# A change to a kernel

A Trainium2 kernel in Tile. Each change is traced through the code before it is run; then its result is given, and at the end why.

## The reference

~~~python
import math
import jax, jax.numpy as jnp
from jax import lax
import numpy as np
D_MODEL = 1024
BATCH = 1
SEQ = 1024
DEPTH = 2
N_META = 16
CHUNK = 64
N_PAD = (-N_META) % CHUNK
DN_HEADS = 4
DN_HEAD_DIM = 128
DN_WIDTH = DN_HEADS * DN_HEAD_DIM
SC_GROUPS = 4
SC_WIDTH = D_MODEL - DN_WIDTH
MIX_WIDTH = DN_WIDTH + SC_WIDTH
DN_CONV = 3
SC_CONV = 3
D_FF = ((-(-8 * D_MODEL // 3) + 255) // 256) * 256
RMS_EPS = 1e-6
L2_EPS = 1e-6
IN_SIZES = (3 * DN_WIDTH, DN_WIDTH, 2 * DN_HEADS, 2 * DN_HEADS, SC_WIDTH, SC_WIDTH, SC_WIDTH)
IN_WIDTH = 4 * DN_WIDTH + 4 * DN_HEADS + 3 * SC_WIDTH
kernel_name = "hymba_gdn_shortconv_encoder"
def rmsnorm(x, w):
    xf = x.astype(jnp.float32)
    y = xf * lax.rsqrt(jnp.mean(xf * xf, axis=-1, keepdims=True) + RMS_EPS)
    return (y * w.astype(jnp.float32)).astype(x.dtype)
def l2norm(x):
    xf = x.astype(jnp.float32)
    return xf * lax.rsqrt(jnp.sum(xf * xf, axis=-1, keepdims=True) + L2_EPS)
def depthwise_conv_centred(x, w):
    K, C = w.shape
    return lax.conv_general_dilated(
        x, w.astype(x.dtype)[:, None, :], window_strides=(1,),
        padding=[(K // 2, K // 2)], dimension_numbers=('NWC', 'WIO', 'NWC'),
        feature_group_count=C)
def chunk_gated_delta_rule(q, k, v, g, beta):
    Bsz, T, H, Dk = q.shape
    Dv = v.shape[-1]
    N = T // CHUNK
    def to_chunks(t):
        return jnp.swapaxes(t.reshape((Bsz, N, CHUNK) + t.shape[2:]), 2, 3)
    q = to_chunks(q) * (Dk ** -0.5)
    k = to_chunks(k)
    v = to_chunks(v)
    g = to_chunks(g)
    beta = to_chunks(beta)
    G = jnp.cumsum(g, axis=-1)
    incl = jnp.tril(jnp.ones((CHUNK, CHUNK), dtype=bool))
    strict = jnp.tril(jnp.ones((CHUNK, CHUNK), dtype=bool), -1)
    decay_mat = jnp.exp(jnp.where(incl, G[..., :, None] - G[..., None, :], -jnp.inf))
    kb = k * beta[..., None]
    vb = v * beta[..., None]
    M = jnp.where(strict, jnp.einsum('bnhid,bnhjd->bnhij', kb, k) * decay_mat, 0.0)
    A = M + jnp.eye(CHUNK, dtype=M.dtype)
    u = lax.linalg.triangular_solve(A, vb, left_side=True, lower=True, unit_diagonal=True)
    w = lax.linalg.triangular_solve(A, kb * jnp.exp(G)[..., None], left_side=True, lower=True,
                                    unit_diagonal=True)
    attn = jnp.einsum('bnhid,bnhjd->bnhij', q, k) * decay_mat
    q_dec = q * jnp.exp(G)[..., None]
    k_dec = k * jnp.exp(G[..., -1:] - G)[..., None]
    g_last = jnp.exp(G[..., -1])
    def step(S, inp):
        u_c, w_c, qd_c, kd_c, a_c, gl_c = inp
        v_new = u_c - jnp.einsum('bhcd,bhde->bhce', w_c, S)
        o = jnp.einsum('bhcd,bhde->bhce', qd_c, S) + jnp.einsum('bhij,bhje->bhie', a_c, v_new)
        S = S * gl_c[..., None, None] + jnp.einsum('bhcd,bhce->bhde', kd_c, v_new)
        return S, o
    S0 = jnp.zeros((Bsz, H, Dk, Dv), jnp.float32)
    xs = tuple(jnp.moveaxis(t, 1, 0) for t in (u, w, q_dec, k_dec, attn, g_last))
    _, o = lax.scan(step, S0, xs)
    o = jnp.transpose(o, (1, 0, 3, 2, 4))
    return o.reshape(Bsz, T, H, Dv)
def hybrid_mixer(h, w_in, conv_qkv_w, a_log, dt_bias, dn_norm_w, sc_conv_w, w_out):
    Bsz, L, _ = h.shape
    proj = h @ w_in.astype(h.dtype)
    idx = list(np.cumsum(IN_SIZES)[:-1])
    qkv, z, b_raw, a_raw, sc_b, sc_c, sc_h = jnp.split(proj, idx, axis=-1)
    qkv = jax.nn.silu(depthwise_conv_centred(qkv, conv_qkv_w))
    q, k, v = jnp.split(qkv, 3, axis=-1)
    q = l2norm(q.reshape(Bsz, L, DN_HEADS, DN_HEAD_DIM))
    k = l2norm(k.reshape(Bsz, L, DN_HEADS, DN_HEAD_DIM))
    v = v.reshape(Bsz, L, DN_HEADS, DN_HEAD_DIM).astype(jnp.float32)
    beta = jax.nn.sigmoid(b_raw.astype(jnp.float32)).reshape(Bsz, L, 2, DN_HEADS)
    g = -jnp.exp(a_log.astype(jnp.float32)) * jax.nn.softplus(
        a_raw.astype(jnp.float32).reshape(Bsz, L, 2, DN_HEADS) + dt_bias.astype(jnp.float32))
    def lpad(t):
        return jnp.pad(t, ((0, 0), (N_PAD, 0)) + ((0, 0),) * (t.ndim - 2))
    def flip(t):
        return jnp.flip(t, axis=1)
    qp, kp, vp, gp, bp = lpad(q), lpad(k), lpad(v), lpad(g), lpad(beta)
    o_fwd = chunk_gated_delta_rule(qp, kp, vp, gp[:, :, 0], bp[:, :, 0])
    o_bwd = flip(chunk_gated_delta_rule(flip(qp), flip(kp), flip(vp),
                                        flip(gp[:, :, 1]), flip(bp[:, :, 1])))
    o = (o_fwd + o_bwd)[:, N_PAD:]
    o = o * lax.rsqrt(jnp.mean(o * o, axis=-1, keepdims=True) + RMS_EPS)
    zf = z.astype(jnp.float32).reshape(Bsz, L, DN_HEADS, DN_HEAD_DIM)
    o = (o * dn_norm_w.astype(jnp.float32) * jax.nn.silu(zf)).reshape(Bsz, L, DN_WIDTH)
    o = o.astype(h.dtype)
    y_sc = sc_b * depthwise_conv_centred(sc_c * sc_h, sc_conv_w)
    mix = jnp.concatenate([o, y_sc], axis=-1)
    return mix @ w_out.astype(h.dtype)
def swiglu(h, w_gate_up, w_down):
    gate, up = jnp.split(h @ w_gate_up.astype(h.dtype), 2, axis=-1)
    return (jax.nn.silu(gate) * up) @ w_down.astype(h.dtype)
def setup_inputs(seed: int = 0) -> dict:
    key = jax.random.key(seed)
    ks = jax.random.split(key, 16)
    f32 = jnp.float32
    x = jax.random.normal(ks[0], (BATCH, SEQ, D_MODEL), f32)
    meta_tokens = jax.random.normal(ks[1], (N_META, D_MODEL), f32)
    norm1_w = 1.0 + 0.01 * jax.random.normal(ks[2], (DEPTH, D_MODEL), f32)
    w_in = jax.random.normal(ks[3], (DEPTH, D_MODEL, IN_WIDTH), f32) * D_MODEL ** -0.5
    conv_qkv_w = jax.random.normal(ks[4], (DEPTH, DN_CONV, 3 * DN_WIDTH), f32) * DN_CONV ** -0.5
    a_log = jnp.log(jax.random.uniform(ks[5], (DEPTH, 2, DN_HEADS), f32, minval=1.0, maxval=16.0))
    dt = jnp.exp(jax.random.uniform(ks[6], (DEPTH, 2, DN_HEADS), f32,
                                    minval=math.log(1e-3), maxval=math.log(1e-1)))
    dt_bias = dt + jnp.log(-jnp.expm1(-dt))
    dn_norm_w = 1.0 + 0.01 * jax.random.normal(ks[7], (DEPTH, DN_HEAD_DIM), f32)
    sc_conv_w = jax.random.normal(ks[8], (DEPTH, SC_CONV, SC_WIDTH), f32) * SC_CONV ** -0.5
    w_out = jax.random.normal(ks[9], (DEPTH, MIX_WIDTH, D_MODEL), f32) * MIX_WIDTH ** -0.5
    norm2_w = 1.0 + 0.01 * jax.random.normal(ks[10], (DEPTH, D_MODEL), f32)
    w_gate_up = jax.random.normal(ks[11], (DEPTH, D_MODEL, 2 * D_FF), f32) * D_MODEL ** -0.5
    w_down = jax.random.normal(ks[12], (DEPTH, D_FF, D_MODEL), f32) * D_FF ** -0.5
    final_norm_w = 1.0 + 0.01 * jax.random.normal(ks[13], (D_MODEL,), f32)
    return {"x": x, "meta_tokens": meta_tokens, "norm1_w": norm1_w, "w_in": w_in,
            "conv_qkv_w": conv_qkv_w, "a_log": a_log, "dt_bias": dt_bias,
            "dn_norm_w": dn_norm_w, "sc_conv_w": sc_conv_w, "w_out": w_out,
            "norm2_w": norm2_w, "w_gate_up": w_gate_up, "w_down": w_down,
            "final_norm_w": final_norm_w}
def reference(x, meta_tokens, norm1_w, w_in, conv_qkv_w, a_log, dt_bias, dn_norm_w,
              sc_conv_w, w_out, norm2_w, w_gate_up, w_down, final_norm_w):
    Bsz = x.shape[0]
    meta = jnp.broadcast_to(meta_tokens.astype(x.dtype)[None], (Bsz, N_META, D_MODEL))
    h = jnp.concatenate([meta, x], axis=1)
    for l in range(DEPTH):
        h = h + hybrid_mixer(rmsnorm(h, norm1_w[l]), w_in[l], conv_qkv_w[l], a_log[l],
                             dt_bias[l], dn_norm_w[l], sc_conv_w[l], w_out[l])
        h = h + swiglu(rmsnorm(h, norm2_w[l]), w_gate_up[l], w_down[l])
    h = rmsnorm(h, final_norm_w)
    return h[:, N_META:]
_drawn_inputs = setup_inputs
def setup_inputs(seed=0):
    import zlib
    import numpy as np
    out = dict(_drawn_inputs(seed))
    spreads = {}
    factors = {'meta_tokens': 2.865,
     'norm1_w': 3.116,
     'dn_norm_w': 8.0,
     'norm2_w': 6.153,
     'final_norm_w': 5.486}
    for name, (base, spread) in spreads.items():
        noise = np.random.default_rng([zlib.crc32(name.encode()), seed]).standard_normal(out[name].shape)
        drawn = base * np.exp(spread * noise) if base else spread * noise
        out[name] = __import__('jax').numpy.asarray(drawn.astype(out[name].dtype))
    for name, factor in factors.items():
        out[name] = (out[name] * factor).astype(out[name].dtype)
    return out
~~~

## The kernel

This version passes the check below. Parts that the changes do not touch are left out, as marked.

~~~python
from contextlib import ExitStack
import concourse.bass as bass
import concourse.tile as tile
from concourse import mybir
from concourse._compat import with_exitstack
F32 = mybir.dt.float32
F32R = mybir.dt.float32r
BF16 = mybir.dt.bfloat16
AF = mybir.ActivationFunctionType
ALU = mybir.AluOpType
DEPTH = 2
D = 1024
KT = 8
NMETA = 16
L = 1040
H = 4
HD = 128
FT = 22
# ... lines 19 to 25 left out
P_W = 2 * P_L + 8
FULL = [(0, 348), (348, 694), (694, 1040)]
TAIL = [(16, 528), (528, 1040)]
LATE = [(14, 356), (356, 698), (698, 1040)]
NP = FT // 2
BLOCKS = (3, 3, 3, 2)
@with_exitstack
def trunk(ctx: ExitStack, tc: tile.TileContext, xT, w_in, w_ba, w_out, w_gu, w_dn,
          par_d, alog_d, dtb_d, cst_d, eye_d, out):
    nc = tc.nc
    sb = ctx.enter_context(tc.tile_pool(name="sb", bufs=1))
    wp = ctx.enter_context(tc.tile_pool(name="wp", bufs=3))
    dram = ctx.enter_context(tc.tile_pool(name="dram", bufs=1, space=bass.MemoryType.DRAM))
    psp = ctx.enter_context(tc.tile_pool(name="psp", bufs=2, space=bass.MemoryType.PSUM))
    cnt = [0]
    def nm(p):
        cnt[0] += 1
        return f"{p}_{cnt[0]}"
    def big(tag, dt=F32):
        return sb.tile([128, 4, L], dt, tag=tag, name=nm(tag))
    def row(tag, dt=F32, bufs=1):
        return sb.tile([128, L], dt, tag=tag, bufs=bufs, name=nm(tag))
    def t2k(tag):
        return sb.tile([128, 4, 128], F32, tag="ck2", bufs=5, name=nm(tag))
    def c4k(tag="c"):
        return sb.tile([128, L], F32, tag="c", bufs=2, name=nm(tag))
    def bank(tag):
        return psp.tile([128, 512], F32, tag=tag, bufs={"acc": 3, "a": 1, "f": 2, "b": 2}[tag], name=nm("p" + tag))
    def pa():
        return bank("a")
    turn = [0]
    def pacc():
        return bank("acc")
    def pwide():
        turn[0] += 1
        return bank(("acc", "f", "acc", "f", "acc")[turn[0] % 5])
    def pfirst():
        turn[0] += 1
        return bank(("f", "f", "acc")[turn[0] % 3])
    dep = mybir.DependencyInfo(mybir.DependencyClass.Sync, mybir.DependencyReason.DATA)
    def after(ins, prev):
        if prev is not None:
            tc.add_manual_dep(ins.ins, prev.ins.name, dep, reason="order")
        return ins
    def at_prio(p):
        tc.cur_priority = p
    mm = nc.tensor.matmul
    act = nc.scalar.activation
    tt = nc.vector.tensor_tensor
    stt = nc.vector.scalar_tensor_tensor
    ts = nc.vector.tensor_scalar
    ptt = nc.gpsimd.tensor_tensor
    dma = nc.sync.dma_start
    adma = nc.scalar.dma_start
    qdma = nc.gpsimd.dma_start
    par = sb.tile([128, P_W], F32, name="par")
    dma(par, par_d)
    ones = sb.tile([128, 128], F32, name="ones")
    nc.vector.memset(ones, 1.0)
    epsc = sb.tile([128, 1], F32, name="epsc")
    act(out=epsc, in_=ones[:, 0:1], func=AF.Copy, scale=EPS)
    spin = bank("a")
# ... lines 88 to 94 stand in the diff
        if raw is None:
            raw = wp.tile([128, WK, 128], F32, tag="raw", bufs=2, name=nm("raw"))
        dma(raw[:, 0:kk, :], src)
        lastw[0] = act(out=hi, in_=raw[:, 0:kk, :], func=AF.Copy)
        lastw[1] = tt(out=lo, in0=raw[:, 0:kk, :], in1=hi.bitcast(F32), op=ALU.subtract)
    def wload(src, nk):
        res = []
        step = min(nk, WK)
        for k0 in range(0, nk, step):
            kk = min(step, nk - k0)
            hi = wp.tile([128, WK, 128], F32R, tag="whi", name=nm("whi"))
            lo = wp.tile([128, WK, 128], F32R, tag="wlo", name=nm("wlo"))
            wsplit(src[:, k0:k0 + kk, :], hi[:, 0:kk, :], lo[:, 0:kk, :])
            for k in range(kk):
                res.append((hi[:, k, :], lo[:, k, :]))
        return res
    def dense_by_halves(ws, xs, chunks, evac, tags):
        banks = [bank(t) for t in tags]
        K = len(xs)
        for a in range(0, K, K // 2):
            for ps, (n0, n1) in zip(banks, chunks):
                for k in range(a, a + K // 2):
                    (wh, wl), (xh, xl) = ws[k], xs[k]
                    mm(ps[:, :n1 - n0], wh, xh[:, n0:n1], start=(k == 0), stop=False)
                    mm(ps[:, :n1 - n0], wh, xl[:, n0:n1], start=False, stop=False)
# ... lines 120 to 126 stand in the diff
    def dense(ws, xs, chunks, evac, pool=None):
        for (n0, n1) in chunks:
            n = n1 - n0
            ps = (pool or pacc)()
            K = len(xs)
            here = tc.cur_priority
            if mmp[0] is not None:
                at_prio(mmp[0])
            for k in range(K):
                (wh, wl), (xh, xl) = ws[k], xs[k]
                mm(ps[:, :n], wh, xh[:, n0:n1], start=(k == 0), stop=False)
                mm(ps[:, :n], wh, xl[:, n0:n1], start=False, stop=False)
                mm(ps[:, :n], wl, xh[:, n0:n1], start=False, stop=(k == K - 1))
            if mmp[0] is not None:
                mmp[0] = tc.cur_priority
                at_prio(here)
            here = tc.cur_priority
            if evp[0] is not None:
                at_prio(evp[0])
            evac(ps[:, :n], n0, n1)
# ... lines 147 to 153 stand in the diff
    def split_scaled(h, wcol, xh, xl):
        act(out=xh, in_=h, func=AF.Copy, scale=wcol)
        return stt(out=xl, in0=h, scalar=wcol, in1=xh.bitcast(F32), op0=ALU.mult, op1=ALU.subtract)
    def add_sq(h, ss, first, add=nc.vector.tensor_tensor, dve=False, prev=None):
        if first:
            after(act(out=ss, in_=h, func=AF.Square), prev)
        else:
            sq = c4k("sq")[:, 0:h.shape[1]]
            if dve:
                after(tt(out=sq, in0=h, in1=h, op=ALU.mult), prev)
            else:
                after(act(out=sq, in_=h, func=AF.Square), prev)
            add(out=ss, in0=ss, in1=sq, op=ALU.add)
    cols = {}
    spread = [None]
    def final_scale(parts):
        nt = sum(t.shape[1] for t in parts[0]) // 128
        ps = bank("a")
        for j in range(nt):
            for i, ts_ in enumerate(parts):
                t = ts_[j // 2][:, 128 * (j % 2):128 * (j % 2) + 128]
                mm(ps[:, j:j + 1], t, ones[:, 0:1], start=(i == 0), stop=(i == len(parts) - 1))
        r = sb.tile([128, 4], F32, tag="st", bufs=2, name=nm("rt"))[:, 0:nt]
        act(out=r, in_=ps[:, 0:nt], func=AF.Sqrt, scale=1.0 / D, bias=cols["eps"])
        nc.vector.reciprocal(out=r, in_=r)
        dg = t2k("dg")[:, 0:nt, :]
        spread[0] = tt(out=dg, in0=ident.unsqueeze(1).to_broadcast([128, nt, 128]), in1=r.unsqueeze(2).to_broadcast([128, nt, 128]), op=ALU.mult)
        bc = bank("b")
        for j in range(nt):
            mm(bc[:, 128 * j:128 * j + 128], ones, dg[:, j, :], start=True, stop=True)
        return bc[:, 0:128 * nt]
    def finish_bc(ss, n0, n1, dst, ps=None):
        e = (n1 - n0) // 4
        sums = ps is None
        ps = bank("a") if sums else ps
        for j in range(4 if sums else 0):
            mm(ps[32 * j:32 * j + 32, 0:e], ones[:, 0:32], ss[:, n0 + e * j:n0 + e * j + e], start=True, stop=True, skip_group_check=True)
        r = c4k("r")[:, 0:e]
        act(out=r, in_=ps[:, 0:e], func=AF.Sqrt, scale=1.0 / D, bias=cols["eps"])
        nc.vector.reciprocal(out=r, in_=r)
        dma(dst[:, 0:e], r.rearrange("(a b) c -> a b c", b=32)[:, 0, :])
        if 4 * e == L:
            dma(ss[:, n0:n1], dst.rearrange("a e -> (a e)").partition_broadcast(128))
        else:
            dma(ss[:, n0:n1].rearrange("p (a e) -> p a e", a=4), dst[:, 0:e].partition_broadcast(128))
    S = [(("a0", "a1", "a2"), "a3"), (("b0", "b1", "b2"), "b3")]
    def new_x(tags):
        (t0, t1, t2), r = tags
        A, B, C = big(t0, F32R), big(t1, F32R), big(t2, F32R)
        R = [row(r, F32R, 3) for _ in range(3)] + [row(r + "f", F32R)]
        return [(A[:, k, :], B[:, k, :]) for k in range(4)] + [(C[:, k, :], R[k]) for k in range(4)]
    x = new_x(S[0])
    h0 = [big(S[1][0][0]), big(S[1][0][1])]
    ss = row("rstd")
    hv = [h0[m // 4][:, m % 4, :] for m in range(KT)]
    lasts = []
    pre = {}
    for m in range(KT):
        cs = FULL if m == 0 else [(0, L)]
        for (n0, n1) in cs:
            dma(hv[m][:, n0:n1], xT[m][:, n0:n1])
            if n0 == 0 and m == 0:
                pre[4] = wload(w_in[0, 4], KT)
# ... lines 217 to 231 left out
    jobs.extend([None, lambda: first_sums(0), lambda: first_sums(4)])
# ... lines 233 to 252 left out
    for l in range(DEPTH):
# ... lines 254 to 275 left out
        def conv(src, dst, wc, prev=None, a=0):
            b = a + 2 if a else 0
            after(act(out=dst[:, b:L], in_=src[:, b:L], func=AF.Copy, scale=pcol(wc + 1)), prev)
# ... lines 279 to 319 left out
            for d in range(2):
                tt(out=sv[0][:, 36 * d:36 * d + 36].rearrange("p (c h) -> p c h", c=9), in0=psv[:, :, 1, 4 * d:4 * d + 4],
                   in1=dtb[:, l, 4 * d:4 * d + 4].unsqueeze(1).to_broadcast([128, 9, 4]), op=ALU.add)
                ts(out=sv[0][:, 72 + 36 * d:108 + 36 * d].rearrange("p (c h) -> p c h", c=9), in0=psv[:, :, 0, 4 * d:4 * d + 4], scalar1=-1.0, scalar2=None, op0=ALU.mult)
            act(out=sv[1], in_=sv[0], func=AF.Abs)
            act(out=sv[1], in_=sv[1], func=AF.Exp, scale=-1.0)
            ts(out=sv[2], in0=sv[1], scalar1=2.0, scalar2=None, op0=ALU.add)
            nc.vector.reciprocal(out=sv[2], in_=sv[2])
            tt(out=sv[1], in0=sv[1], in1=sv[2], op=ALU.mult)
            tt(out=sv[2], in0=sv[1], in1=sv[1], op=ALU.mult)
            ts(out=sv[3], in0=sv[2], scalar1=1.0 / 17.0, scalar2=None, op0=ALU.mult)
            for q in (15, 13, 11, 9, 7, 5, 3):
                stt(out=sv[3], in0=sv[3], scalar=1.0 / q, in1=sv[2], op0=ALU.add, op1=ALU.mult)
            stt(out=sv[3], in0=sv[3], scalar=1.0, in1=sv[1], op0=ALU.add, op1=ALU.mult)
            ts(out=sv[0], in0=sv[0], scalar1=0.0, scalar2=None, op0=ALU.max)
            stt(out=sv[0], in0=sv[3], scalar=2.0, in1=sv[0], op0=ALU.mult, op1=ALU.add)
            nA = scr[:, 600:608]
            act(out=nA, in_=alog[:, l, :], func=AF.Exp)
            ts(out=nA, in0=nA, scalar1=-1.0, scalar2=None, op0=ALU.mult)
            for d in range(2):
                tt(out=g[:, d], in0=sv[0][:, 36 * d:36 * d + 36].rearrange("p (c h) -> p c h", c=9),
                   in1=nA[:, 4 * d:4 * d + 4].unsqueeze(1).to_broadcast([128, 9, 4]), op=ALU.mult)
                ts(out=g[:, d, 0, :], in0=g[:, d, 0, :], scalar1=mask16, scalar2=None, op0=ALU.mult)
            psG = bank("b")
            for d in range(2):
                mm(psG[:, 36 * d:36 * d + 36], (utri, ltri)[d], fl(g)[:, 36 * d:36 * d + 36], start=True, stop=True)
            mm(psG[:, 72:144], ones, fl(g), start=True, stop=True)
            ts(out=fl(negG), in0=psG[:, 0:72], scalar1=-1.0, scalar2=None, op0=ALU.mult)
            psT = bank("b")
            nc.tensor.transpose(psT[0:72, 0:128], fl(negG), ident)
            grows = gt[0:72, 2, 0:128]
            nc.vector.tensor_copy(grows, psT[0:72, 0:128])
            dma(gd, grows)
            tt(out=fl(nGb), in0=fl(negG), in1=sv[0][:, 72:144], op=ALU.subtract)
            act(out=fl(negE), in_=psG[:, 0:72], func=AF.Exp)
            ts(out=fl(negE), in0=fl(negE), scalar1=-1.0, scalar2=None, op0=ALU.mult)
            tt(out=fl(bkd), in0=psG[:, 72:144], in1=fl(nGb), op=ALU.add)
            act(out=fl(bkd), in_=fl(bkd), func=AF.Exp)
            act(out=fl(gl), in_=psG[:, 72:144], func=AF.Exp)
            return g, negG, nGb, negE, gl, bkd
        kq = {"q": big(Y[0][1]), "k": big(Y[0][0])}
        QT, KTt = kq["q"], kq["k"]
        if last:
            nc.gpsimd.memset(QT[:, :, 0:16], 0.0)
        def normalise(dst, l2, r):
            r4 = row(Y[1] + "f")[:, 0:260]
            act(out=r4, in_=l2[:, 0:260], func=AF.Sqrt, scale=1.0, bias=epsc)
            nc.vector.reciprocal(out=r4, in_=r4)
            for h in range(H):
                qdma(rnd[r + h].rearrange("(a c) -> a c", a=4), r4.rearrange("(a b) c -> a b c", b=32)[:, h, :])
            for h in range(H):
                bc = c4k("bc")
                qdma(bc, rnd[r + h].partition_broadcast(128))
                tt(out=dst[:, h, :], in0=dst[:, h, :], in1=bc, op=ALU.mult)
        B = [slice(32 * b, 32 * b + 32) for b in range(4)]
        def to_tokens(src, half, col, q, prev=None):
            s0 = 16 + 512 * half
            kt = t2k("kt").rearrange("p a b -> p (a b)")
            after(nc.vector.transpose(out=kt, in_=src[:, s0:s0 + 512]), prev)
            for a in range(4):
                q(vkd[1 + 4 * half:5 + 4 * half, :, col[0], col[1] + 32 * a:col[1] + 32 * a + 32].rearrange("c (b i) j -> i (c b) j", i=32),
                  kt[B[a]].rearrange("i (t j) -> i t j", j=32))
# ... lines 382 to 392 stand in the diff
        dtd = dram.tile([9, 2, 128, 512], F32, name=nm("dtd"))
        Pd, Pv = [], []
        Z0 = P0
        def span(c):
            return (16, 0) if c == 0 else (128, 16 + 128 * (c - 1))
        ptm = []
        def chunk_p(c):
            if not Pd:
                Pd.extend(sb.tile([128, 4 * L], F32, tag=f"P{d}", name=nm("P")) for d in range(2))
                Pv.extend(p[:, 0:4096].rearrange("p (q i) -> p q i", i=128) for p in Pd)
                p_ = sb.tile([128, 4 * L], F32, tag=Y[0][2], name=nm("ptm"))
                ptm.extend(p_[:, 512 * i:512 * i + 512].rearrange("p (h i) -> p h i", h=4) for i in range(8))
            n, s0 = span(c)
            kk = bank("b").rearrange("p (h i) -> p h i", h=4)
            for h in range(H):
                mm(kk[0:n, h, 0:n], KTt[:, h, s0:s0 + n], KTt[:, h, s0:s0 + n], start=True, stop=True)
            for d in (dirs0 if c == 0 else (0, 1)):
                gr = ptm[(2 * c + d) % 8]
                qdma(gr[0:n, :, 0:n], gd[36 * d + 4 * c:36 * d + 4 * c + 4, 0:n].partition_broadcast(n))
                tt(out=gr[0:n, :, 0:n], in0=gr[0:n, :, 0:n], in1=off[0:n, d, 0:n].unsqueeze(1).to_broadcast([n, 4, n]), op=ALU.add)
                for h in range(H):
                    act(out=gr[0:n, h, 0:n], in_=gr[0:n, h, 0:n], func=AF.Exp, scale=-1.0, bias=nGb[0:n, d, c, h:h + 1])
                adma(dtd[c, d].rearrange("p (h i) -> p h i", h=4)[0:n, :, 0:n], gr[0:n, :, 0:n])
                dst = P0[d] if c == 0 else Pv[d][:, 4 * c - 4:4 * c, :]
                tt(out=dst, in0=kk[0:n, :, 0:n], in1=gr[0:n, :, 0:n], op=ALU.mult)
            if c == 8:
                mrow = row(Y[1] + "f")
                for d in dirs0:
                    meta(d, mrow[32 * d:32 * d + 4, 0:768].rearrange("p (w a b) -> p w a b", w=3, a=16))
        def meta(d, mt):
            Wm, Zm, Tm = (mt[:, i] for i in range(3))
            qdma(m0d[d, 0].rearrange("h j i -> j h i"), P0[d])
            qdma(Wm, m0d[d, 0])
            qdma(Zm, eye_d[0:4, :, :][:, 0:16, 0:16])
            for s in (range(15, 0, -1) if d == 0 else range(0, 15)):
                r0, r1, a0, a1 = (0, s, s, 16) if d == 0 else (s + 1, 16, 0, s + 1)
                sh = [4, r1 - r0, a1 - a0]
                ptt(out=Tm[:, r0:r1, a0:a1], in0=Wm[:, r0:r1, s:s + 1].to_broadcast(sh), in1=Zm[:, s:s + 1, a0:a1].to_broadcast(sh), op=ALU.mult)
                ptt(out=Zm[:, r0:r1, a0:a1], in0=Zm[:, r0:r1, a0:a1], in1=Tm[:, r0:r1, a0:a1], op=ALU.subtract)
            qdma(m0d[d, 1], Zm)
            qdma(P0[d], m0d[d, 1].rearrange("h j i -> j h i"))
        def chunk_a(c):
            n, s0 = span(c)
            qk = bank("b").rearrange("p (h i) -> p h i", h=4)
            low(lambda: [mm(qk[0:n, h, 0:n], KTt[:, h, s0:s0 + n], QT[:, h, s0:s0 + n], start=True, stop=True) for h in range(H)])
            if c > 0:
                raw = t2k("qk")
                act(out=raw, in_=qk, func=AF.Copy)
                dma(qkd[c], raw.rearrange("p a b -> p (a b)"))
                return
            for d in dirs0:
                dt_ = t2k("dt")
                adma(dt_[0:n, :, 0:n], dtd[c, d].rearrange("p (h i) -> p h i", h=4)[0:n, :, 0:n])
                tt(out=at0[d], in0=qk[0:n, :, 0:n], in1=dt_[0:n, :, 0:n], op=ALU.mult)
        tmp0 = []
        subs = {}
        Tm = None
        def sub_start():
            nonlocal Tm
            tmp0.append(big(Y[0][2]))
            Tm = sb.tile([128, 2, 128], F32, tag="off", name=nm("Tm")).rearrange("p a b -> p (a b)")
            v = [tmp0[0][:, i, 0:1024] for i in range(4)]
            for d in range(2):
# ... lines 456 to 461 left out
                subs[d] = W, Xi
        def substitute(d):
            W, Xi = subs[d]
            prev = subs.get("end")
            for j in (range(0, 31) if d == 0 else range(31, 0, -1)):
# ... lines 467 to 469 left out
                after(tt(out=t, in0=W[:, i0:i1, j:j + 1].to_broadcast(sh), in1=Xi[:, j:j + 1, a0:a1].to_broadcast(sh), op=ALU.mult), prev)
                prev = None
                subs["end"] = tt(out=Xi[:, i0:i1, a0:a1], in0=Xi[:, i0:i1, a0:a1], in1=t, op=ALU.subtract)
        def invert(d):
            P_ = Pv[d]
            W, Xi = subs[d]
# ... lines 476 to 478 left out
            nc.vector.transpose(out=XB.rearrange("p q c -> p c q"), in_=Xi.rearrange("p i c -> p c i"))
            nc.vector.transpose(out=ZB.rearrange("p q i -> p i q"), in_=Xi)
            for b in range(4):
                act(out=P_[B[b], :, B[b]], in_=ZB[B[b]], func=AF.Copy)
            pairs = [(0, 1), (2, 3)] if d == 0 else [(3, 2), (1, 0)]
            QS = tmp[:, 2, 0:1024].rearrange("p (q c) -> p q c", q=32)
            X64 = tmp[:, 0:2, :].rearrange("p a b -> p (a b)")[:, 0:2048].rearrange("p (q c) -> p q c", q=32)
            halves = [slice(0, 16), slice(16, 32)]
            def fb(c):
                return bank("fb"[d]).rearrange("p (q c) -> p q c", c=c)
            def first():
                for qs in halves:
                    ps = fb(32)
                    low(lambda: [mm(ps[B[s], q - qs.start, :], P_[B[f], q, B[s]], XB[B[f], q, :], start=True, stop=True, skip_group_check=True)
                                 for q in range(qs.start, qs.stop) for (f, s) in pairs])
                    for (f, s) in pairs:
                        act(out=QS[B[s], qs, :], in_=ps[B[s]], func=AF.Copy, scale=-1.0)
            def second():
                for qs in halves:
                    ps = fb(32)
                    low(lambda: [mm(ps[B[f], q - qs.start, :], QS[B[s], q, :], P_[B[s], q, B[s]], start=True, stop=True, skip_group_check=True)
                                 for q in range(qs.start, qs.stop) for (f, s) in pairs])
                    for (f, s) in pairs:
                        act(out=P_[B[f], qs, B[s]], in_=ps[B[f]], func=AF.Copy)
            def third():
                f, s = pairs[0]
                fo, so = 32 * (f % 2), 32 * (s % 2)
                for qs in halves:
                    ps = fb(32)
                    low(lambda: [mm(ps[B[s], q - qs.start, :], P_[B[s], q, B[s]], QS[B[s], q, :], start=True, stop=True) for q in range(qs.start, qs.stop)])
                    act(out=X64[B[s], qs, fo:fo + 32], in_=ps[B[s]], func=AF.Copy)
                    nc.vector.tensor_copy(X64[B[f], qs, fo:fo + 32], XB[B[f], qs, :])
                    nc.vector.tensor_copy(X64[B[s], qs, so:so + 32], XB[B[s], qs, :])
                    nc.vector.memset(X64[B[f], qs, so:so + 32], 0.0)
            F_, S_ = (slice(0, 64), slice(64, 128)) if d == 0 else (slice(64, 128), slice(0, 64))
            def merges(a, b):
                pa_, pb_ = (fb(64) if q is not None else None for q in (a, b))
                def products():
                    for q in range(8):
                        if a is not None:
                            mm(pa_[S_, q, :], P_[F_, 8 * a + q, S_], X64[F_, 8 * a + q, :], start=True, stop=True)
                        if b is not None:
                            mm(pb_[F_, q, :], X64[S_, 8 * b + q, :], P_[S_, 8 * b + q, S_], start=True, stop=True)
                low(products)
                if a is not None:
                    act(out=X64[S_, 8 * a:8 * a + 8, :], in_=pa_[S_], func=AF.Copy, scale=-1.0)
                if b is not None:
                    act(out=P_[F_, 8 * b:8 * b + 8, S_], in_=pb_[F_], func=AF.Copy)
            steps = [(0, None), (1, 0), (2, 1), (3, 2), (None, 3)]
            return [first, second, third] + [lambda a=a, b=b: merges(a, b) for a, b in steps]
        l2s = {}
        def sums(which, q, sq_):
            if which not in l2s:
                l2s[which] = bank("f")
            for j, (n0, n1) in enumerate([(260 * j, 260 * j + 260) for j in range(4)]):
                mm(l2s[which][32 * j:32 * j + 32, :n1 - n0], sel[:, 3 - q:35 - q], sq_[:, n0:n1], start=(q == 0), stop=(q == 3), skip_group_check=True)
            if q == 3 and which == "k":
                normalise(KTt, l2s["k"], 4)
            elif q == 3:
                query_lengths(l2s["q"])
        def query_lengths(l2):
            r4 = t2k("r4").rearrange("p a b -> p (a b)")[:, 0:260]
            nc.vector.tensor_copy(r4, l2[:, 0:260])
            for h in range(H):
                qdma(rnd[h].rearrange("(a c) -> a c", a=4), r4.rearrange("(a b) c -> a b c", b=32)[:, h, :])
            rows = t2k("rows").rearrange("p a b -> p (a b)")[0:36, 0:128]
            for h in range(H):
                qdma(rows[9 * h:9 * h + 1, 0:16], rnd[h:h + 1, 0:16])
                qdma(rows[9 * h + 1:9 * h + 9, :], rnd[h, 16:L].rearrange("(c p) -> c p", p=128))
            def turn():
                ps = pa()
                low(lambda: nc.tensor.transpose(ps[:, 0:36], rows, ident[0:36, 0:36]))
                ts(out=g[:, 0].rearrange("p c h -> p h c"), in0=ps[:, 0:36].rearrange("p (h c) -> p h c", h=4), scalar1=HD * EPS, scalar2=HD * EPS * EPS, op0=ALU.mult, op1=ALU.add)
            jobs.append(turn)
        def lengths(which, q, row_, buf):
            b = 16 if last and which == "q" else 0
            act(out=row_[:, b:L], in_=row_[:, b:L], func=AF.Silu)
            act(out=buf, in_=row_, func=AF.Square)
            jobs.append(lambda: sums(which, q, buf))
        seq = (4, 5, 6, 7, 0, 1, 2, 3)
        for pos, i in enumerate(seq):
            hh = pos % 4
            if pos == 2:
                gate_weights()
                evp[0] = base - 60000
            t = trow()
            late = pos < (2, 1)[l]
            if l > 0 and pos == 0:
                dense_by_halves(wload(w_in[l, i], KT), x, FULL, to_row_late(t), first_banks)
            else:
                inproj(i, to_row_late(t) if late else to_row(t), pfirst if l == 0 and pos == 1 else None, qchunks if i < 4 else FULL)
            def convolved(hi=None, lo=None, i=i, hh=hh, t=t, late=late):
                if late:
                    after(tt(out=t, in0=t, in1=rstd, op=ALU.mult), lo)
                dst = (QT if i < 4 else KTt)[:, hh, :]
                conv(t, dst, P_CV + 3 * i, hi, q0 if i < 4 else 0)
                if i >= 4:
                    lengths("k", hh, dst, t)
            if l == 0 and pos == 0:
                held = convolved
                continue
            if l == 0 and pos == 1:
                pre[seq[2]] = wload(w_in[l, seq[2]], KT)
                held(*lastw)
            convolved()
            if pos == 2:
                g, negG, nGb, negE, gl, bkd = gates()
            nxt = seq[pos + 1] if pos < 7 else 8
            if nxt not in pre:
                pre[nxt] = wload(w_in[l, nxt], KT)
            if pos == 3:
                jobs2.extend([None, None, None] + [lambda c=c: chunk_p(c) for c in range(9)])
        for hh in range(4):
            lengths("q", hh, QT[:, hh, :], c4k("sq"))
        qs_ = jobs[-4:]
        del jobs[-4:]
        jobs.extend([None, None, None, lambda: [f() for f in qs_]])
        assert not jobs2
        sub_start()
        substitute(0)
        mmp[0] = base + 1000000
        def z_tile(m):
            t = trow()
            inproj(12 + m, to_row(t), chunks=ochunks)
            t = t[:, o0:L]
            act(out=t, in_=t, func=AF.Silu)
            nc.gpsimd.tensor_scalar(out=t, in0=t, scalar1=pcol(P_DN), scalar2=1.0, op0=ALU.mult, op1=ALU.mult)
            dma(szd[m][:, o0:L], t)
        def low(f):
            here = tc.cur_priority
            at_prio(mmp[0])
            f()
            mmp[0] = tc.cur_priority
            at_prio(here)
        def v_store(i, v, c0):
            if c0 == 0:
                vm = t2k("vm")[:, 0, 0:32]
                nc.vector.transpose(out=vm, in_=v[:, 0:32])
                for a in range(4):
                    adma(vkd[0, 0:16, 0, 128 * i + 32 * a:128 * i + 32 * a + 32], vm[32 * a:32 * a + 16])
            else:
                to_tokens(v, c0 // 4, (0, 128 * i), adma)
# ... lines 621 to 629 stand in the diff
                jobs3.extend([None] * (2 * l) + invert(0))
            inproj(8 + i, to_row(t))
            v = trow() if i % 2 == 0 else row(Y[1] + "f")
            conv(t, v, P_CV + 3 * (8 + i))
            act(out=v, in_=v, func=AF.Silu)
            jobs.extend([lambda i=i, v=v, c0=c0: v_store(i, v, c0) for c0 in (0, 1, 5)])
        def sc_tile(i):
            t0 = trow()
            inproj(16 + 3 * i, to_row(t0), chunks=qchunks)
            ptt(out=t0[:, q0:L], in0=t0[:, q0:L], in1=rstd[:, q0:L], op=ALU.mult)
            def times(t):
                def f(ps, n0, n1):
                    tt(out=t[:, n0:n1], in0=ps, in1=t[:, n0:n1], op=ALU.mult)
                return f
            inproj(17 + 3 * i, times(t0), chunks=qchunks)
            t2 = trow()
            conv(t0, t2, P_SC + 3 * i, a=q0)
            if i < 3:
                t1 = trow()
                inproj(18 + 3 * i, to_row(t1), chunks=ochunks)
                ptt(out=t2[:, o0:L], in0=t2[:, o0:L], in1=t1[:, o0:L], op=ALU.mult)
                dma(yd[i][:, o0:L], t2[:, o0:L])
            else:
                ptt(out=t2[:, o0:L], in0=t2[:, o0:L], in1=rstd[:, o0:L], op=ALU.mult)
                inproj(18 + 3 * i, times(t2), chunks=ochunks)
            return t2
        y3 = None
        for j, q in enumerate((4, 5, 0, 6, 7, 1, 2, 3)):
            if j == 3:
                jobs3.extend(invert(1))
            if q < 4:
                y3 = sc_tile(q)
            else:
                z_tile(q - 4)
            if j == 0:
# ... lines 665 to 671 stand in the diff
        St = [t2k("S") for _ in range(2)]
        vvs = [c4k("vv") for _ in range(2)]
        bk = [[bank("f"), bank("f")], [bank("b"), bank("b")]]
        fin = row(Y[1] + "f")
        nfin = [0]
        done = set()
        def v4(t, p=128):
            return t[0:p].rearrange("p (h e) -> p h e", h=4)
        def scan_step(d, c, first, final):
            n = 16 if c == 0 else 128
            s0 = 0 if c == 0 else 16 + 128 * (c - 1)
            base = d * 2048
            V, K, A, Dt = (rec[:, base + 512 * i:base + 512 * i + 512].rearrange("p (h e) -> p h e", h=4) for i in range(4))
            need_o = not (c == 0 and d == 0)
            again = need_o and (c == 0 or c in done)
            Qs = [QT[:, h, s0:s0 + n] for h in range(4)]
            ob = None
            if again:
                ob = fin[:, 512 * (nfin[0] % 2):512 * (nfin[0] % 2) + 512]
                nfin[0] += 1
            dma(V[0:n].rearrange("p h e -> p (h e)"), vkd[c, 0:n, 0, :])
            if not final:
                dma(K[0:n].rearrange("p h e -> p (h e)"), vkd[c, 0:n, 1, :])
            if c > 0:
                dma(A.rearrange("p h e -> p (h e)"), qkd[c])
                dma(Dt.rearrange("p h e -> p (h e)"), dtd[c, d])
                Zs = [Pv[d][:, (c - 1) * 4 + h, :] for h in range(4)]
                As = [A[:, h, :] for h in range(4)]
                if again:
                    dma(ob, od[c])
            else:
                Zs = [Z0[d][:, h, :] for h in range(4)]
                As = [at0[d][:, h, :] for h in range(4)]
            b0, b1 = (v4(t) for t in bk[d])
            vv = vvs[d]
            vn, vs = v4(vv[:, 0:512]), v4(vv[:, 512:1024])
            if first:
                r = V
            else:
                ks = b0
                for h in range(H):
                    mm(ks[0:n, h, :], KTt[:, h, s0:s0 + n], St[d][:, h, :], start=True, stop=True)
                r = vn
                for h in range(H):
                    stt(out=r[0:n, h, :], in0=ks[0:n, h, :], scalar=negE[0:n, d, c, h:h + 1], in1=V[0:n, h, :], op0=ALU.mult, op1=ALU.add)
            vr = b1
            for h in range(H):
                mm(vr[0:n, h, :], Zs[h], r[0:n, h, :], start=True, stop=True)
            if c > 0:
                tt(out=A, in0=A, in1=Dt, op=ALU.mult)
            if need_o and not first:
                qs = b0
                for h in range(H):
                    mm(qs[0:n, h, :], Qs[h], St[d][:, h, :], start=True, stop=True)
                if again and c > 0:
                    for h in range(H):
                        o_ = v4(ob)[0:n, h, :]
                        stt(out=o_, in0=qs[0:n, h, :], scalar=negE[0:n, d, c, h:h + 1], in1=o_, op0=ALU.mult, op1=ALU.subtract)
                else:
                    e = negE[0:n, d, c, :].unsqueeze(2).to_broadcast([n, 4, 128])
                    tt(out=(v4(ob) if again else Dt)[0:n], in0=qs[0:n], in1=e, op=ALU.mult)
            for h in range(H):
                if not final:
# ... lines 735 to 839 left out
        def half(ap, z):
# ... lines 841 to 854 left out
        def out_part(z, m):
            dense(out_weights(m), os_, hcut[z], add_h(m), pwide)
            v, sv = half(hr[m][:, o0:L], z), half(ss[:, o0:L], z)
# ... lines 858 to 868 left out
        def t_split(T, src, z, k0):
            hi, lo = (t[:, k0:k0 + 2, :].rearrange("p k (g e) -> p k g e", g=2) for t in T)
            s = half(src[:, k0:k0 + 2, o0:L], z)
            act(out=hi, in_=s, func=AF.Copy)
            tt(out=lo, in0=s, in1=hi.bitcast(F32), op=ALU.subtract)
        def hx(k, z):
            return half(hr[k][:, o0:L], z)
# ... lines 876 to 918 left out
        def part(t, z, j):
            v = half(t[:, o0:L], z)
# ... lines 921 to 1068 left out
        def b_load(fh, z, i):
# ... lines 1070 to 1072 left out
            dma(to.rearrange("p (g e) -> p g e", g=2), half(ad[NP * fh + i][:, o0:L], z))
# ... lines 1074 to 1123 left out
        for f in range(FT):
# ... lines 1125 to 1131 left out
            end = f == FT - 1
            if f >= NE:
                W["A11"] = w_op(A11)
            if end:
# ... lines 1136 to 1142 left out
            for n, a in ([("S3", A21), ("A22", A22), ("S4", s2t)] if end else
# ... lines 1144 to 1156 left out
            def p3(j):
                prod(ps["c", j], W["S4"], T["B22"], j, False)
                (gadd if end else gset)(ps["c", j], j)
            def p6(j):
                prod(ps["b", j], W["S2"], T["T2"], j, True)
                (gset if end else gadd)(ps["b", j], j)
# ... lines 1163 to 1177 left out
            if end:
# ... lines 1179 to 1192 left out
            if f < NP:
                tt(out=gv[:, 0:NB].rearrange("p (g e) -> p g e", g=2), in0=half(uv, 1), in1=half(uv, 0), op=ALU.subtract)
# ... lines 1195 to 1200 left out
        def squares(q, z):
            v, sv = hx(q, z), half(ss[:, o0:L], z)
# ... lines 1203 to 1211 left out
        def split_next(q, z):
            xh, xl = (half(t[:, o0:L], z) for t in x[q])
            split_scaled(hx(q, z), par[:, (l + 1) * P_L + P_N1 + q:(l + 1) * P_L + P_N1 + q + 1], xh, xl)
        def next_rows(q):
            if q == 0:
                x.clear()
                A = big(Y[0][0], F32R)
                x.extend((A[:, 2 * k, :], A[:, 2 * k + 1, :]) for k in range(2))
            elif q == 2:
                R = [row(Y[1], F32R, 3) for _ in range(3)] + [row(Y[1] + "f", F32R)]
                x.extend((R[2 * k], R[2 * k + 1]) for k in range(2))
            else:
                B, C = big(Y[0][1], F32R), big(Y[0][2], F32R)
                x.extend((t[:, 2 * k, :], t[:, 2 * k + 1, :]) for t in (B, C) for k in range(2))
# ... lines 1226 to 1255 left out
        def scaled(bc, pieces, rows=range(KT), prev=None):
            for m in rows[::2]:
                for q in (m, m + 1):
                    for i, (n0, n1) in enumerate(pieces):
                        v = hr[q][:, n0:n1]
                        after(tt(out=v, in0=bc[:, 256 * i:256 * i + 256], in1=v, op=ALU.mult), prev)
# ... lines 1262 to 1280 left out
        for u, (p, b, m) in enumerate(UNITS):
            if b == 1 and p in FIRST:
                dh, z = FIRST[p]
                q = 4 * dh + m
                after(dma(hx(q, z), half(hd[q][:, o0:L], z)), unit_end)
# ... lines 1286 to 1334 left out
def layout(**inp):
# ... lines 1336 to 1340 left out
    def tiles(w, kt):
        d, k, m = w.shape
        return np.ascontiguousarray(w.reshape(d, kt, 128, m // 128, 128).transpose(0, 3, 2, 1, 4))
# ... lines 1344 to 1396 left out
~~~

## The check

Each version is built for the chip and then run in the instruction-level simulator with its race detector on. The run must end, and the outputs must be finite and agree with the reference within bounds. A version can fail by a data race, a semaphore race, a deadlock, NaN or inf, wrong values, a read of memory that it has not written, or a refusal by the build. The simulator fills memory that was never written with NaN and refuses most reads of bytes that still belong to an earlier tile. Tile gives a tile its slot at its first write; tiles of one tag take their slots in the order in which the code first writes them, while other ready work may be reordered; a deadlock over slots is found when the kernel is built.

## Change 1, to the kernel above

~~~diff
--- before.py
+++ after.py
@@ -88,7 +88,7 @@
     [mm(spin[:, 0:128], ones, ones, start=True, stop=True) for _ in range(13)]
     mmp = [None]
     evp = [None]
-    jobs, jobs2, jobs3 = [], [], []
+    jobs, jobs2, jobs3, jobs4 = [], [], [], []
     lastw = [None, None]
     def wsplit(src, hi, lo, raw=None):
         kk = src.shape[1]
@@ -120,7 +120,7 @@
                     mm(ps[:, :n1 - n0], wl, xh[:, n0:n1], start=False, stop=(k == K - 1))
                 if a > 0:
                     evac(ps[:, :n1 - n0], n0, n1)
-                    for q in (jobs, jobs2, jobs3):
+                    for q in (jobs, jobs2, jobs3, jobs4):
                         f = q.pop(0) if q else None
                         if f is not None:
                             f()
@@ -147,7 +147,7 @@
             if evp[0] is not None:
                 evp[0] = tc.cur_priority
                 at_prio(here)
-            for q in (jobs, jobs2, jobs3):
+            for q in (jobs, jobs2, jobs3, jobs4):
                 f = q.pop(0) if q else None
                 if f is not None:
                     f()
@@ -382,11 +382,11 @@
         def k_turn(h, half):
             if half is None:
                 kt = t2k("kt")[:, :, 0:32]
-                after(nc.vector.transpose(out=kt, in_=KTt[:, :, 0:32]), subs["end"])
+                after(nc.vector.transpose(out=kt, in_=KTt[:, :, 0:32]), None)
                 for a in range(4):
                     dma(vkd[0, 0:16, 1, :].rearrange("i (h a j) -> a i h j", h=4, a=4)[a], kt[32 * a:32 * a + 16])
             else:
-                to_tokens(KTt[:, h, :], half, (1, 128 * h), dma, subs["end"])
+                to_tokens(KTt[:, h, :], half, (1, 128 * h), dma)
         at0 = [sb.tile([16, 4, 16], F32, tag=f"at0{d}", name=nm("at0")) for d in range(2)]
         P0 = [sb.tile([16, 4, 16], F32, tag=f"P0{d}", name=nm("P0")) for d in range(2)]
         dirs0 = [0] if last else [0, 1]
@@ -621,9 +621,9 @@
         ca = [0, 1, 8, 2, 7, 3, 6, 4, 5]
         for i in range(4):
             t = trow()
-            if i == 0:
+            if i == 3:
                 turns = [(0, None)] + [(h, half) for half in range(2) for h in range(H)]
-                jobs2.extend([lambda n=n: [k_turn(*a) for a in turns[2 * n:2 * n + 2]] for n in range(5)] + [None])
+                jobs4.extend([lambda a=a: k_turn(*a) for a in turns])
             if i == 2:
                 jobs2.extend([None if last and c == 0 else lambda c=c: chunk_a(c) for c in ca])
             if i == 3:
@@ -665,7 +665,7 @@
                 substitute(1)
         mmp[0] = None
         evp[0] = None
-        assert not (jobs or jobs2 or jobs3)
+        assert not (jobs or jobs2 or jobs3 or jobs4)
         top = tc.cur_priority
         rec = sb.tile([128, 4 * L], F32, tag=Y[0][2], name=nm("rec"))
         O = QT
~~~

### Trace

1. The hunks, in order.
- Hunk 1: adds the list `jobs4`. It touches no buffer.
- Hunk 2: `dense_by_halves` also pops one entry of `jobs4` per evacuated chunk.
- Hunk 3: `dense` does the same, after `jobs3`.
- Hunk 4: `k_turn` loses the manual edge to `subs["end"]`. It touches the VectorE transposes from `KTt` into `t2k("kt")` (tag "ck2", bufs=5) and the sync DMAs into `vkd[..., 1, ...]`.
- Hunk 5: the nine turns move from `jobs2` at i == 0 (five jobs and a None) to `jobs4` at i == 3 (nine jobs).
- Hunk 6: the assert covers `jobs4`.

2. Hunks 1 to 3. `jobs4` is empty until i == 3 of layer 0 and must be empty again at the assert. In `dense_by_halves` the extra pop therefore yields None. No instruction is added there.

3. Pop count. The body of `inproj` is left out; the count takes one `dense` call per `inproj`. FULL and LATE have three chunks and TAIL has two.
- `jobs4` is filled at i == 3 before `inproj(8 + 3)`, which gives pops 1 to 3 with FULL.
- `z_tile(0)` and `z_tile(1)` give at least two pops each, and `sc_tile(0)` has three projections, giving at least six.
- Layer 0 with three chunks: turns 0-2 in v tile 3, turns 3-5 in `z_tile(0)`, turns 6-8 in `z_tile(1)`.
- With two-chunk `ochunks`: turns 0-2, then 3-4, then 5-6, then 7-8 inside `sc_tile(0)`.
Nine entries drain by j = 2 of eight, so the assert holds for `jobs4`.

4. `jobs2` timing. The old six entries were added at i == 0. They drained in the three pops of i == 0 and the three pops of i == 1. At i == 2 the queue was empty, and it is empty now. `chunk_a` for c = 0, 1, 8 runs at i == 2, for c = 2, 7, 3 at i == 3, and for c = 6, 4, 5 afterwards. These positions match the passing version, so the "b" bank order does not move.

5. Removed edge. Did `after(..., subs["end"])` guard data? `subs["end"]` is the last `tt` on `Xi` in `substitute(0)`, which touches `W`, `Xi` and `t`. The transposes read `KTt` and write a fresh "ck2" tile. The printed `sub_start` takes its space from `big(Y[0][2])` and tag "off", while `KTt` is `big(Y[0][0])`. These are different tiles, so the edge only set the order on VectorE. `after(ins, None)` returns `ins`, and `to_tokens` has the default `prev=None`. Both calls are legal.

6. Writers of `KTt`. `conv`, `lengths` and `normalise(KTt, l2s["k"], 4)` are all traced in pos 0 to 3 and their jobs, before `chunk_p`. The turns were traced after that point before the change and are traced later now. The read-after-write on the tile is tracked. Between the old and new positions, `chunk_a` only reads `KTt`. No printed line allocates tag `Y[0][0]` again before the scan, which itself still reads `KTt`.

7. Readers of `vkd[..., 1, :]`. The only printed reader is `dma(K[0:n]..., vkd[c, 0:n, 1, :])` in `scan_step`, traced after the assert.
- Turn (0, None) writes chunk 0, rows 0:16, 512 columns.
- Turn (h, 0) writes chunks 1:5 and turn (h, 1) writes chunks 5:9. The columns are 128h + 32a to 128h + 32a + 32 for a = 0..3.
The list `turns` is unchanged and each entry runs once through `lambda a=a`, so coverage is complete. `v_store` writes column group 0, which is disjoint. The allocation of `vkd` is left out; `szd` and `yd` style scratch goes through the DRAM pool, where accesses are tracked.

8. Slot order of "ck2", five slots of 2 KiB per partition. Per pop the trace order is `jobs`, `jobs2`, `jobs3`, `jobs4`. At i == 3:
- pop 1: `vm` of v tile 2, `qk` raw of c=2, `kt` turn 0;
- pop 2: `kt` for v, raw of c=7, `kt` turn 1;
- pop 3: `kt` for v, raw of c=3, `kt` turn 2.
Then `z_tile(0)` repeats the pattern with v tile 3 and c = 6, 4, 5. Each of these tiles is written once and read by DMAs traced directly after it. Its release depends only on those DMAs. A DMA's inputs are its own tile and DRAM. No tile in this stretch is read after a later "ck2" tile is first written. The printed exceptions held longer are `rows` and `St`.
- `rows` lives until `turn()` pops from `jobs`. The job list [None, None, None, sums] pops across i == 0 and the first pop of i == 1. Next come the `v_store` jobs of tile 0, then `turn`. It holds one slot of five, with four rotating.
- `St` is first written in the scan, after all nine `kt` tiles in tag order.
No group needs more than five live slots.

9. Deadlock through engine order. Without the edge, can an early transpose block VectorE? A `kt` tile is first written in code order within "ck2". Turn 0 cannot take its slot before `vm` of v tile 2 and raw of c=2. Those depend on `inproj(10)`, its `conv` and the `qk` matmuls. The scheduler places a transpose when a slot is free and its predecessors in the tag are placed. Every predecessor depends only on earlier-traced work. One path needs a test: raw of c=2 is an ACT copy out of a "b" bank. `invert(1)` also uses "b" banks but is queued at j == 3, after all turns. `invert(0)` uses "f" banks and no printed "ck2" tile; lines 476 to 478 are left out. No cycle appears in the printed lines.

10. Sync queue neighbours. The 36 store DMAs now sit among `wsplit` loads, `dma(qkd[c], ...)` and `dma(szd[m]...)`. A store waiting for its transpose can delay a later weight load. The transpose needs only `KTt` and a slot freed by earlier DMAs, so the wait ends.

11. VectorE neighbours. Each transpose has one SBUF input starting at partition 0. The Trainium skill, "VectorE: DVE Perf Modes", names the hang only behind an instruction with two SBUF inputs in different quadrants. The printed `substitute` operations slice `[:, ...]` from partition 0. A transpose slipping between them touches other tiles and carries no state across instructions.

12. Space. No tag, shape or `bufs` value changes, and PSUM stays at 3 + 1 + 2 + 2 = 8 banks.

13. Weighing. The change moves tracked work later in the trace and drops an edge that guarded no data. The riskiest new access is the later write of `vkd[..., 1, :]` against the scan's load of `K`. `assert not (jobs or jobs2 or jobs3 or jobs4)` closes it, since every store is traced before `scan_step`. A slot deadlock on "ck2" through unseen lines remains the residual risk, and the printed lines do not produce one. The version is expected to pass.

Verdict before the run: it passes the check (chance of passing: 85 in 100).

### Result

The version produced NaN or inf.

~~~text
NonfiniteError: pa_203_1804 has 448 nan elements, 9.722222222222223%
~~~

## Trying a fix

The message reports 448 NaN elements in `pa_203_1804`, a tile of tag "a"; 448 at 9.7222 percent makes 4608 = 128 * 36, the shape of `ps[:, 0:36]` in `turn`. `rows` is 36 by 128, but row 9h receives only columns 0:16. The other 112 columns of four rows, 448 elements, are never written, yet `nc.tensor.transpose` reads them. Earlier the `kt` tiles of the turns at i == 0 likely left finite bytes in that "ck2" slot. The line `if i == 3:` moves them after `rows`, so the slot can still be unwritten in layer 0. A repair can give `rows` defined contents before its DMAs. One memset from partition 0 does that; the gaps begin at partitions 9, 18 and 27 too, and moving the turns back would only hide the gap.

~~~diff
--- before.py
+++ after.py
@@ -543,4 +543,5 @@
                 qdma(rnd[h].rearrange("(a c) -> a c", a=4), r4.rearrange("(a b) c -> a b c", b=32)[:, h, :])
             rows = t2k("rows").rearrange("p a b -> p (a b)")[0:36, 0:128]
+            nc.gpsimd.memset(rows, 1.0)
             for h in range(H):
                 qdma(rows[9 * h:9 * h + 1, 0:16], rnd[h:h + 1, 0:16])
~~~

All 36 by 128 elements are then finite, and the tracked DMAs overwrite the real lengths afterwards. The padding becomes a small positive value in `g`, for tokens that chunk 0 does not have. The memset takes the slot of `rows` in the same tag order and on the Pool queue that already issued its first write, so no space is added. The printed `kt`, `vm` and `qk` tiles are fully written where read. A left-out reader of stale bytes or a hidden race remains possible. Chance of passing: 88 in 100.

The patched version passed the check.

The run confirms that defining all of `rows` before its DMAs lets this version pass. The patch cures the fault: the gap now holds 1.0 whatever slot the tile gets, and the later turns and the removed edge stay. It gives up nothing of the change; it adds one Pool memset, which the DMAs into `rows` wait for. The patched version was not run on a chip. That the `kt` tiles had filled this slot remains likely, not shown.

## Why change 1 failed

That memory never written holds NaN is the checker's rule. What most likely protected `rows` before was slot history: the pops of i == 0 traced six `kt` tiles, five of them written in full, through five "ck2" slots. Why that read was not refused as stale is not shown. Chip harm is unsettled: the gap maps to partitions 16:128 of chunk 0 in `g[:, 0]`, outside its 16 tokens, and the readers are left out.

The trace in hindsight. Step 8 reached the tile and checked only its lifetime: "`rows` lives until `turn()` pops from `jobs`". It never compared what is written with what is read, and it examined "ck2" where the turns arrived, not at i == 0 and i == 1 where they left. Listing the "ck2" tiles of layer 0 traced before `query_lengths` shows six `kt` tiles before the change and no printed tile after it. Step 13 ranked the `vkd` write as the riskiest access and missed this.

Step 8's pop list is also off. By its own job order, i == 1 pops the sums and two stores of v tile 0. Then i == 2 pops the third store, `turn` and `vm` of tile 1. So i == 3 pops two `kt` of tile 1 and then `vm` of tile 2. With three chunks, `z_tile(0)` then pops two `kt` of tile 2 and `vm` of tile 3, not the three stores of tile 3. Step 9 repeats that error, without effect on the result.

To carry over. When a change moves or removes tiles of a shared pool tag, list the tiles that now come first in that tag. For each of them, compare the ranges written under its own name with the ranges read, since a partly written tile may have relied on an earlier tile's leftovers.
